# A change to a kernel

A Trainium2 kernel in raw Bass. Each change is traced through the code before it is run; then its result is given, and at the end why.

## The inputs

From the reference program:

~~~python
D_MODEL = 1024
BATCH = 1
SEQ = 512
DEPTH = 2
GRID_W = 64
CTX_LEN = 256
HEAD_DIM = 64
MIX_HALF = D_MODEL // 2
N_MOD = 9
D_FF = ((8 * D_MODEL // 3 + 127) // 128) * 128
EPS = 1e-6
ROPE_THETA = 10000.0
NEG = -1e30
N_EVEN = (DEPTH + 1) // 2
N_ODD = DEPTH // 2
A_HEADS = MIX_HALF // HEAD_DIM
A_KV_HEADS = A_HEADS // 4
WINDOW = 128
A_BLOCK = 128
A_W = A_HEADS * HEAD_DIM
A_KV = A_KV_HEADS * HEAD_DIM
B_GROUPS = MIX_HALF // HEAD_DIM
B_CHUNK = 128
B_W = B_GROUPS * HEAD_DIM
EVEN_SPLIT = [A_W, A_W + A_KV, A_W + 2 * A_KV, A_W + 2 * A_KV + B_W]
EVEN_IN = A_W + 2 * A_KV + 2 * B_W
EVEN_MIX = A_W + B_W
POOL_WINDOWS = (2, 4, 8, 16)
C_GROUPS = len(POOL_WINDOWS)
C_W = MIX_HALF
C_GROUP_W = C_W // C_GROUPS
D_HEADS = MIX_HALF // HEAD_DIM
D_W = D_HEADS * HEAD_DIM
NA_ROWS = 8
NA_COLS = 16
ODD_SPLIT = [C_W, C_W + D_W, C_W + 2 * D_W]
ODD_IN = C_W + 3 * D_W
ODD_MIX = C_W + D_W
DEPTH_2 = 1
HEAD_DIM_2 = 128
DN_HEADS = D_MODEL // 256
CONV_WIDTH = 4
CHUNK = 64
def setup_inputs(seed=0):
    out = dict(first_inputs(seed))
    for name, value in second_inputs(seed + 1).items():
        if name != "x":
            out[name + "_2"] = value
    return out
def setup_inputs(seed=0):
    import zlib
    import numpy as np
    out = dict(_drawn_inputs(seed))
    spreads = {}
    factors = {'ctx': 2.836,
     'a_q_gain': 8.0,
     'a_k_gain': 8.0,
     'a_sink': 8.0,
     'b_v_gain': 7.67,
     'b_bias': 3.44,
     'c_scale': 2.851,
     'd_q_gain': 8.0,
     'd_k_gain': 8.0,
     'd_rpb': 8.0,
     'norm_w_2': 5.685,
     'dn_dt_bias_2': 8.0,
     'dn_norm_w_2': 8.0,
     'q_norm_w_2': 8.0,
     'k_norm_w_2': 8.0}
    for name, (base, spread) in spreads.items():
        noise = np.random.default_rng([zlib.crc32(name.encode()), seed]).standard_normal(out[name].shape)
        drawn = base * np.exp(spread * noise) if base else spread * noise
        out[name] = jnp.asarray(drawn.astype(out[name].dtype))
    for name, factor in factors.items():
        out[name] = (out[name] * factor).astype(out[name].dtype)
    return out
~~~

## The kernel

This version passes the check below. Parts that the changes do not touch are left out, as marked.

~~~python
import concourse.bass as bass
from concourse import mybir
import numpy as np
from contextlib import ExitStack
P = 128
D = 1024
KD = D // P
TX, TC = 512, 256
T = TX + TC
DFF = 2816
NJ = DFF // P
PARTS = ((0, 8), (8, 7), (15, 7))
EPS = 1e-6
NEG = -1e30
NMOD = 9
WMAX = KD * P
NRAW, NW, AHEAD = 4, 3, 2
ADA_TILES = 144
ADA_START = 16
ADA_FFN = 64
NBA = 8
class Steps:
    def __init__(self, sem, order):
        self.sem, self.order = sem, list(order)
    def at(self, tile, name):
        return tile // 2 * len(self.order) + self.order.index((tile % 2, name)) + 1
class Stage:
    def __init__(self, name, tiles, chunks, tokens):
        self.name, self.tiles, self.chunks, self.tokens = name, tiles, chunks, tokens
        self.n = []
class Tile:
    def __init__(self, n, stage, k):
        self.n, self.stage, self.k = n, stage, k
        self.words = stage.chunks * P if stage.name != "ada" else 2 * 512
        self.slot, self.free = None, None
def plan():
    stages = []
# ... lines 38 to 54 left out
    def add(stage):
        tile = Tile(len(tiles), stage, len(stage.n))
        stage.n.append(tile.n)
        tiles.append(tile)
# ... lines 59 to 70 left out
def build(nc, t):
    f32, f32r = mybir.dt.float32, mybir.dt.float32r
    ALU, ACT, AX = mybir.AluOpType, mybir.ActivationFunctionType, mybir.AxisListType
    STAGES = plan()
    ST = {s.name: s for s in STAGES}
    TILES, ADA = stream(STAGES)
    NTILES = len(TILES)
    PROD = [x for x in TILES if x.stage is not ADA]
    ctx = ExitStack()
    with ctx:
        place = {"at": (nc.sbuf_base + 63) // 64 * 64}
        def region(size):
            a = place["at"]
            place["at"] = a + (size + 63) // 64 * 64
            return a
        def sb(name, at, shape, dt=f32):
            return nc.alloc_sbuf_tensor_at(name, [P] + list(shape), dt, offset=at)
        def words(*shape):
            return 4 * int(np.prod(shape))
        H_AT = region(words(KD, T))
        ZH_AT = region(words(KD, T))
        ZL_AT = region(words(KD, T))
        RAW_AT = region(words(NRAW, WMAX))
        WH_AT = region(words(NW, WMAX))
        WL_AT = region(words(NW, WMAX))
        R_SIZE = 24 * words(T)
        R_AT = region(R_SIZE)
        SCR_AT = region(words(4, T))
        def small(name, shape, dt=f32):
            return sb(name, region(words(*shape)), shape, dt)
# ... lines 101 to 113 left out
        mod = small("mod", [2, NMOD, KD, 2])
        amul = small("amul", [2, 3, KD, 2])
        ngain = small("ngain", [2, 3, KD])
        eps_c = small("eps_c", [4])
        scc = small("scc", [KD, 2])
        scc4 = sb("scc4", region(words(KD, 4)), [KD, 4], f32r)
        sel4 = small("sel4", [2])
        adarow = small("adarow", [2, 512])
        adab = small("adab", [2, NMOD * KD])
        csc = small("csc", [KD, 2])
        cols = small("cols", [64])
        ncol = small("ncol", [T // P])
        nmx = small("nmx", [4])
        rsum = small("rsum", [4])
        esink = small("esink", [4])
        rinv = small("rinv", [4])
        dncol = small("dncol", [13, 16])
        psum = ctx.enter_context(nc.psum_tensor("psum", [P, 4096], f32))
        assert place["at"] <= nc.sbuf_usable_end, place["at"]
        AQ, AK, BV, DQ, DK, CS, NW2, DNW, QN, KN, SINK = 0, 1, 2, 6, 7, 8, 12, 20, 21, 24, 27
        NHID = max(n for _, n in PARTS)
        hidh = sb("hidh", R_AT, [NHID, T], f32r)
        hidl = sb("hidl", R_AT + words(NHID, T), [NHID, T], f32r)
        xin = sb("xin", ZH_AT, [6, D])
        ev = sb("ev", R_AT, [15, T])
        e2 = R_AT + words(15, T)
        vdup = sb("vdup", e2, [6, 2, 2, 64])
        wst = sb("wst", e2 + words(6, 256), [8, P])
        bbias = sb("bbias", e2 + words(6, 256) + words(8, P), [4, P])
        e3 = e2 + words(6, 256) + words(8, P) + words(4, P)
        ropea = sb("ropea", e3, [2, TX])
        vvt = sb("vvt", e3, [6, 512])
        assert e3 + words(6, 512) <= R_AT + R_SIZE
        ev_s = sb("ev_s", R_AT + words(7, T), [3, 640])
        ev_pt = sb("ev_pt", R_AT + words(7, T) + words(3, 640), [2, 640])
        ev_mask = sb("ev_mask", R_AT + words(7, T) + words(5, 640), [640])
        ox = sb("ox", R_AT, [8, TX])
        okv = sb("okv", R_AT + words(8, TX), [8, T])
        o2 = R_AT + words(8, TX) + words(8, T)
        ovt = sb("ovt", o2, [6, 512])
        nbias = sb("nbias", o2 + words(6, 512), [2, 1024])
        o3 = o2 + words(6, 512) + words(2, 1024)
        od_s = sb("od_s", SCR_AT, [3, T])
        od_pt = sb("od_pt", o3, [2, T])
        assert o3 + words(4, T) <= R_AT + R_SIZE
        PADP = TX + 16
        pa = sb("pa", o3, [3, PADP])
        pcnt = sb("pcnt", SCR_AT, [4, TX])
        wpool = sb("wpool", o3 + words(3, PADP), [4, P])
        assert 3 * PADP + 4 * P <= 4 * T
        DW = TX + 4
        dn = sb("dn", R_AT, [12, DW])
        d2 = R_AT + words(12, DW)
        dz = sb("dz", d2, [4, TX])
        d3 = d2 + words(4, TX)
        names = ["vb", "kbe", "ke", "et", "lt", "at_", "tt", "uu", "xx", "uc", "wt", "vn", "qe"]
        dnbs = [{}, {}]
        for i, n_ in enumerate(names):
            dnbs[0][n_] = sb("dn0_" + n_, d3 + words(i, 512), [4, P])
        d4 = d3 + words(len(names), 512)
        state = sb("state", d4, [3, 4, P])
        d5 = d4 + words(3, 512)
        assert d5 <= R_AT + R_SIZE, (d5 - R_AT)
        dmask = sb("dmask", SCR_AT, [9, P])
        wconv = sb("wconv", SCR_AT + words(9, P), [12, 4])
        wba = sb("wba", SCR_AT + words(9, P) + words(48), [KD, NBA])
        wbah = sb("wbah", SCR_AT + words(9, P) + words(48 + 64), [KD, NBA], f32r)
        wbal = sb("wbal", SCR_AT + words(9, P) + words(48 + 128), [KD, NBA], f32r)
        cacc = sb("cacc", SCR_AT + words(9, P) + words(48 + 192), [2, TX])
        beside = [sb(f"beside{i}", at, [KD, T]) for i, at in enumerate((H_AT, ZH_AT, ZL_AT))]
        rooms = [b[:, c:c + 4, TX + i:TX + i + P] for b in beside for c in (0, 4) for i in (0, P)]
        rooms.append(sb("dn1_last", d5, [4, P])[:])
        assert d5 + words(512) <= R_AT + R_SIZE
        for n_, room in zip(names, rooms):
            dnbs[1][n_] = room
        dsq = sb("dsq", d3, [2, TX])
        drr = sb("drr", d3 + words(2, TX), [2, TX])
        odnh = sb("odnh", R_AT, [4, TX], f32r)
        odnl = sb("odnl", R_AT + words(4, TX), [4, TX], f32r)
        sw = R_AT + words(8, TX)
        sx = sb("sx", sw, [9, TX])
        s2 = sw + words(9, TX)
        svt = sb("svt", s2, [3, 4, P])
        sw_s = sb("sw_s", s2 + words(12, P), [2, 1280])
        sw_pt = sb("sw_pt", s2 + words(12, P) + words(2, 1280), [2, 1280])
        s3 = s2 + words(12, P) + words(4, 1280)
        oswa = sb("oswa", s3, [4, TX])
        assert s3 + words(4, TX) <= R_AT + R_SIZE
        smask = sb("smask", SCR_AT, [10, P])
        ropeb = sb("ropeb", SCR_AT + words(10, P), [2, TX])
        osh = sb("osh", sw, [4, TX], f32r)
        osl = sb("osl", sw + words(4, TX), [4, TX], f32r)
        gt = sb("gt", sw + words(8, TX), [16, TX])
        outb = sb("outb", sw, [4, D])
        szt = sb("szt", s2 + words(12, P), [4, TX])
        made = {}
        def S(name):
            if name not in made:
                made[name] = ctx.enter_context(nc.semaphore(name))
            return made[name]
        raw_loaded = [S(f"raw_loaded{c}") for c in range(NRAW)]
        w_hi, w_lo, tile_done, drained = S("w_hi"), S("w_lo"), S("tile_done"), S("drained")
        silu_done = S("silu_done")
        DR, SILU = {}, {}
        for i, tile in enumerate(PROD):
            tile.slot = i % 2
            if "_up" in tile.stage.name and tile.k % 2 == 0:
                SILU[tile.n] = len(SILU) + 1
            else:
                DR[tile.n] = len(DR) + 1
            if i >= 2:
                last = PROD[i - 2].n
                tile.free = (silu_done, SILU[last]) if last in SILU else (drained, DR[last])
        ADA_BEFORE, waiting = {}, []
        for tile in TILES[ADA_START:]:
            if tile.stage is ADA:
                waiting.append(tile.n)
            else:
                ADA_BEFORE[tile.n], waiting = waiting, []
        def done(n):
            return n + 1
        def all_drained(stage):
            return DR[stage.n[-1]]
        def acc(n, tokens):
            s = TILES[n].slot
            return psum[:, s * 1024:s * 1024 + tokens]
        def segs(tokens):
            return [(0, TX)] if tokens == TX else [(0, TX), (TX, T)]
        def load_tiles(sp, src):
            for tile in TILES:
                n = tile.n
                if n >= NRAW:
                    sp.wait_ge(w_lo, done(n - NRAW))
                sp.dma_start(raw[:, n % NRAW, 0:tile.words], src(tile)).then_inc(raw_loaded[n % NRAW], 16)
        def split_hi(act, n):
            if n >= NTILES:
                return
            w = TILES[n].words
            act.wait_ge(raw_loaded[n % NRAW], n // NRAW * 16 + 16)
            if n >= NW:
                act.wait_ge(tile_done, done(n - NW))
            nc.scalar.activation(wh[:, n % NW, 0:w], raw[:, n % NRAW, 0:w], ACT.Copy).then_inc(w_hi, 1)
        def split_lo(dve, n):
            if n >= NTILES:
                return
            w = TILES[n].words
            dve.wait_ge(w_hi, n + 1)
            nc.vector.tensor_tensor(wl[:, n % NW, 0:w], raw[:, n % NRAW, 0:w], wh[:, n % NW, 0:w],
                                    ALU.subtract).then_inc(w_lo, 1)
        def products(pe, stage, xh, xl, chunk_ready=None, then=None):
            def chunk(n, q):
                at = TILES[n].slot * 1024
                for j, (w, x) in enumerate(((wh, xh), (wh, xl), (wl, xh))):
                    for s, e in segs(stage.tokens):
                        last = nc.tensor.matmul(
                            psum[:, at + s:at + e],
                            w[:, n % NW, q * P:(q + 1) * P], x[:, q, s:e],
                            start=(q == 0 and j == 0), stop=(q == stage.chunks - 1 and j == 2))
                return last
            def weights(n):
                pe.wait_ge(w_lo, n + 1)
                if TILES[n].free:
                    pe.wait_ge(*TILES[n].free)
            first = 0
            if chunk_ready and not stage.name.endswith("down"):
                first = 2
                pair = stage.n[0:2]
                for n in pair:
                    weights(n)
                for q in range(stage.chunks):
                    chunk_ready(q)
                    for n in pair:
                        last = chunk(n, q)
                        if q == stage.chunks - 1:
                            last.then_inc(tile_done, 1)
            for k in range(first, stage.tiles):
                n = stage.n[k]
                for m in ADA_BEFORE[n]:
                    ada_pe(pe, m)
                weights(n)
                for q in range(stage.chunks):
                    last = chunk(n, q)
                last.then_inc(tile_done, 1)
                if then:
                    then(k)
        def act_tiles(act, stage, use=None):
            for k, n in enumerate(stage.n):
                for m in ADA_BEFORE[n]:
                    ada_act(act, m)
                split_hi(act, n + AHEAD)
                if use:
                    use(n, k)
        def dve_tiles(dve, stage, use):
            for k, n in enumerate(stage.n):
                for m in ADA_BEFORE[n]:
                    ada_dve(dve, m)
                split_lo(dve, n + AHEAD)
                use(n, k)
        def drain_to(dve, stage, dst, lead=0, then=None):
            def use(n, k):
                dve.wait_ge(tile_done, done(n))
                nc.vector.tensor_copy(dst[:, k, lead:lead + stage.tokens], acc(n, stage.tokens)).then_inc(drained, 1)
                if then:
                    then(n, k)
            dve_tiles(dve, stage, use)
        def drain_residual(dve, stage, gate, norm=None):
            def use(n, k):
                dve.wait_ge(tile_done, done(n))
                for g, (s, e) in enumerate(segs(stage.tokens)):
                    a = acc(n, T)[:, s:e]
                    col = gate(k, g)
                    if col is None:
                        last = nc.vector.tensor_tensor(h[:, k, s:e], a, h[:, k, s:e], ALU.add)
                    else:
                        last = nc.vector.scalar_tensor_tensor(h[:, k, s:e], a, col, h[:, k, s:e],
                                                              ALU.mult, ALU.add)
                last.then_inc(drained, 1)
                if norm is not None and k >= 1:
                    add_squares(dve, norm, k - 1, stage.tokens)
            dve_tiles(dve, stage, use)
            if norm is not None:
                add_squares(dve, norm, KD - 1, stage.tokens)
        n_sq, n_add, n_sum, n_sd, n_r, n_t, n_zf, n_hi, n_z = [S(x) for x in
            ("norm_sq", "norm_added", "norm_sum", "norm_sd", "norm_r", "norm_t", "norm_zf", "norm_hi", "norm_z")]
        n_spr, mod_done = S("norm_spread"), S("mod_done")
        SQ_ALL = 2
        NPS, NSUM, MT, ADA_ACC = 2048, 3072, 2816, 3072
        def square(act, k, c, tokens):
            if c >= 2:
                act.wait_ge(n_add, KD * k + c - 1)
            nc.scalar.activation(scr[:, c % 2, 0:tokens], h[:, c, 0:tokens], ACT.Square).then_inc(n_sq, 1)
        def squares_of(act, k, stage):
            def use(n, c):
                act.wait_ge(drained, DR[n])
                square(act, k, c, stage.tokens)
            return use
        def add_squares(dve, k, c, tokens):
            dve.wait_ge(n_sq, KD * k + c + 1)
            s = scr[:, SQ_ALL, 0:tokens]
            if c == 0:
                nc.vector.tensor_copy(s, scr[:, 0, 0:tokens]).then_inc(n_add, 1)
            else:
                dve.wait_ge(n_add, KD * k + c)
                nc.vector.tensor_tensor(s, s, scr[:, c % 2, 0:tokens], ALU.add).then_inc(n_add, 1)
        def norm_pe(pe, k, tokens):
            pe.wait_ge(n_add, KD * (k + 1))
            for a in range(tokens // P):
                last = nc.tensor.matmul(psum[:, NSUM + a:NSUM + a + 1], scr[:, SQ_ALL, a * P:(a + 1) * P],
                                        ones[:, 0:1], start=True, stop=True)
            last.then_inc(n_sum, 1)
            pe.wait_ge(n_r, k + 1)
            for a in range(tokens // P):
                last = nc.tensor.matmul(psum[:, NPS + a * P:NPS + (a + 1) * P],
                                        ncol[:, a:a + 1].to_broadcast([P, P]), ident[:], start=True, stop=True)
            last.then_inc(n_spr, 1)
        MOD_OF_NORM = {0: 4, 1: 10, 2: 16, 3: 22, 4: 28, 5: 34}
        def norm_act(act, k, tokens, scale, bias):
            act.wait_ge(n_sum, k + 1)
            nc.scalar.activation(ncol[:, 0:tokens // P], psum[:, NSUM:NSUM + tokens // P], ACT.Sqrt,
                                 bias=eps_c[:, 0:1], scale=1.0 / D).then_inc(n_sd, 1)
            if k in MOD_OF_NORM:
                act.wait_ge(mod_done, MOD_OF_NORM[k])
            for c in range(KD):
                act.wait_ge(n_t, KD * k + c + 1)
                for g, (s, e) in enumerate(segs(tokens)):
                    last = nc.scalar.activation(scr[:, c % 2, s:e], scr[:, c % 2, s:e], ACT.Identity,
                                                bias=bias(c, g), scale=scale(c, g))
                last.then_inc(n_zf, 1)
                act.wait_ge(n_zf, KD * k + c + 1)
                nc.scalar.activation(zh[:, c, 0:tokens], scr[:, c % 2, 0:tokens], ACT.Copy).then_inc(n_hi, 1)
        def norm_dve(dve, k, tokens):
            factors = psum[:, NPS:NPS + tokens]
            dve.wait_ge(n_sd, k + 1)
            nc.vector.reciprocal(ncol[:, 0:tokens // P], ncol[:, 0:tokens // P]).then_inc(n_r, 1)
            dve.wait_ge(n_spr, k + 1)
            def scaled(c):
                nc.vector.tensor_tensor(scr[:, c % 2, 0:tokens], h[:, c, 0:tokens],
                                        factors, ALU.mult).then_inc(n_t, 1)
            scaled(0)
            scaled(1)
            for c in range(KD):
                dve.wait_ge(n_hi, KD * k + c + 1)
                nc.vector.tensor_tensor(zl[:, c, 0:tokens], scr[:, c % 2, 0:tokens],
                                        zh[:, c, 0:tokens], ALU.subtract).then_inc(n_z, 1)
                if c + 2 < KD:
                    dve.wait_ge(n_z, KD * k + c + 1)
                    scaled(c + 2)
        def after_norm(pe, k):
            return lambda q: pe.wait_ge(n_z, KD * k + q + 1)
        hid_hi, hid_done = S("hid_hi"), S("hid_done")
        NORM_OF_FFN = [0, 2, 3, 5]
        NORM_OF_MIX = {0: 1, 1: 4}
        def modcol(layer, kind):
            return lambda c, g: mod[:, layer, kind, c, g:g + 1]
        def mulcol(layer, s):
            return lambda c, g: amul[:, layer, s, c, g:g + 1]
        def ffn_parts(f):
            return [(ST[f"ffn{f}_up{i}"], ST[f"ffn{f}_down{i}"], f * NJ + at) for i, (at, _) in enumerate(PARTS)]
        def ffn_pe(pe, f):
            k = NORM_OF_FFN[f]
            norm_pe(pe, k, ffn_parts(f)[0][0].tokens)
            for up, down, pairs in ffn_parts(f):
                products(pe, up, zh, zl, after_norm(pe, k) if pairs == f * NJ else None)
                pe.wait_ge(hid_done, pairs + up.tiles // 2)
                products(pe, down, hidh, hidl)
        def ffn_act(act, f):
            k, layer, s = NORM_OF_FFN[f], f // 2, 2 * (f % 2)
            tok = ffn_parts(f)[0][0].tokens
            norm_act(act, k, tok, mulcol(layer, s), modcol(layer, 3 * s))
            for up, down, pairs in ffn_parts(f):
                def silu(n, j):
                    if j % 2 == 0:
                        act.wait_ge(tile_done, done(n))
                        nc.scalar.activation(scr[:, j // 2 % 2, 0:tok], acc(n, tok), ACT.Silu).then_inc(silu_done, 1)
                act_tiles(act, up, silu)
                act_tiles(act, down, squares_of(act, k + 1, down) if down.name.endswith("2") else None)
        def ffn_dve(dve, f):
            k, layer, s = NORM_OF_FFN[f], f // 2, 2 * (f % 2)
            tok = ffn_parts(f)[0][0].tokens
            norm_dve(dve, k, tok)
            for up, down, pairs in ffn_parts(f):
                def hidden(n, j):
                    if j % 2 == 0:
                        return
                    jj, b = j // 2, j // 2 % 2
                    p = scr[:, 2 + b, 0:tok]
                    dve.wait_ge(tile_done, done(n))
                    dve.wait_ge(silu_done, pairs + jj + 1)
                    nc.vector.tensor_tensor(p, scr[:, b, 0:tok], acc(n, tok), ALU.mult).then_inc(drained, 1)
                    dve.wait_ge(drained, DR[n])
                    nc.vector.tensor_copy(hidh[:, jj, 0:tok], p).then_inc(hid_hi, 1)
                    dve.wait_ge(hid_hi, pairs + jj + 1)
                    nc.vector.tensor_tensor(hidl[:, jj, 0:tok], p, hidh[:, jj, 0:tok],
                                            ALU.subtract).then_inc(hid_done, 1)
                dve_tiles(dve, up, hidden)
# ... lines 449 to 451 left out
        def bc(ap, shape):
            return ap.unsqueeze(2).to_broadcast(shape)
        def mid(ap, n):
            return ap.unsqueeze(1).to_broadcast([P, n, ap.shape[-1]])
        chain = {}
        def link(eng, name, ins):
            chain[name] = chain.get(name, 0) + 1
            ins.then_inc(S(name + "_chain"), 1)
            eng.wait_ge(S(name + "_chain"), chain[name])
# ... lines 461 to 469 left out
        ADA_ORDER = [(0, b) for b in (0, 2, 1, 3)] + [(0, b) for b in range(4, 18)] + [(1, b) for b in range(18)]
        ADA_ENDS = (ADA_START, ADA_START + ADA_FFN, ADA_TILES)
        def ada_block(j, lag):
            if j + 1 in ADA_ENDS:
                return j // 4
            b = j // 4 - 1
            return b if j % 4 == lag and 4 * b + 4 not in (0,) + ADA_ENDS else None
        def ada_pe(pe, n):
            j = TILES[n].k
            b = j // 4
            pe.wait_ge(w_lo, n + 1)
            if j % 4 == 0 and b >= 2:
                pe.wait_ge(ada_row, b - 1)
            at = ADA_ACC + b % 2 * 512
            for c in range(2):
                for i, w in enumerate((wh, wl)):
                    last = nc.tensor.matmul(psum[0:4, at:at + 512], scc4[:, j % 4 * 2 + c, :],
                                            w[:, n % NW, c * 512:(c + 1) * 512],
                                            start=(j % 4 == 0 and c == 0 and i == 0),
# ... lines 489 to 500 left out
        def ada_act(act, n):
            split_hi(act, n + AHEAD)
            b = ada_block(TILES[n].k, 0)
            if b is not None:
                act.wait_ge(tile_done, done(ADA.n[4 * b + 3]))
                if b >= 2:
                    act.wait_ge(ada_tr, b - 1)
                at = ADA_ACC + b % 2 * 512
                nc.scalar.activation(adarow[0:4, b % 2, :], psum[0:4, at:at + 512], ACT.Copy).then_inc(ada_row, 1)
        def ada_dve(dve, n):
            split_lo(dve, n + AHEAD)
            b = ada_block(TILES[n].k, 2)
            if b is not None:
                layer, col = ADA_ORDER[b]
# ... lines 515 to 529 left out
        def start_sp(sp):
            for dst, src in first_loads:
                sp.dma_start(dst[:], t[src]).then_inc(first_in, 16)
        def start_pool(pool):
            pool.dma_start(xin[:], t["xin"]).then_inc(misc, 16)
            for dst, src in const_loads:
                pool.dma_start(dst[:], t[src]).then_inc(consts, 16)
            for c in range(KD):
                pool.wait_ge(n_sq, c + 1)
                s = scr[:, SQ_ALL, :]
                if c == 0:
                    nc.gpsimd.tensor_copy(s, scr[:, 0, :]).then_inc(n_add, 1)
                else:
                    pool.wait_ge(n_add, c)
                    nc.gpsimd.tensor_tensor(s, s, scr[:, c % 2, :], ALU.add).then_inc(n_add, 1)
        def wait_consts(eng):
            eng.wait_ge(consts, 16 * len(const_loads))
        def start_pe(pe):
            def transpose_rows(a):
                if a >= 2:
                    pe.wait_ge(x_cp, a - 1)
                for c in range(KD):
                    last = nc.tensor.transpose(psum[:, a % 2 * 1024 + c * P:a % 2 * 1024 + (c + 1) * P],
                                               xin[:, a, c * P:(c + 1) * P], ident[:])
                last.then_inc(x_tr, 1)
# ... lines 555 to 585 left out
        def start_dve(dve):
            dve.wait_ge(scc_hi, 1)
            nc.vector.tensor_tensor(scc4[:, :, 2:4], scc[:], scc4[:, :, 0:2], ALU.subtract).then_inc(scc_lo, 1)
            for n in range(AHEAD):
                split_lo(dve, n)
            wait_consts(dve)
            for j in range(ADA_START):
                ada_dve(dve, ADA.n[j])
# ... lines 594 to 596 left out
            def __init__(self, src, tokens, gain, rope):
                self.src, self.tokens, self.gain, self.rope = src, tokens, gain, rope
        class Group:
            def __init__(self, number, items, width, mean, sq, rr, early):
                self.number, self.items, self.width, self.mean, self.sq, self.rr = number, items, width, mean, sq, rr
                self.early = early
                self.sums, self.spreads, self.rots = (512, (1536, 3584), (2560, 512)) if early else \
                    (0, (1024, 3072), (2048, 2560))
                self.heads = P // width
                at = 0
                for it in items:
                    it.at = at
                    at += it.tokens // P * self.heads
                self.total = at
            def pick(self):
                return sel64[:, 18:20] if self.width == 64 else sel128[:, 18:19]
            def factors(self, it, a):
                if self.heads == 2:
                    return self.sq[:, it.k % 2, a * P:(a + 1) * P]
                return self.rr[:, 0, it.at + a:it.at + a + 1].to_broadcast([P, P])
        groups, counts = {}, {"k": 0, "r": 0}
        hn_rep = S("head_repeated")
        def group(name, items, width, mean, sq, rr, early=0):
            for it in items:
                it.k, it.r = counts["k"], counts["r"]
                counts["k"] += 1
                counts["r"] += it.rope is not None
            groups[name] = Group(len(groups), items, width, mean, sq, rr, early)
        def spread_at(gr, it):
            c = gr.spreads[it.k % 2]
            return psum[:, c:c + it.tokens]
        def rot_at(gr, it):
            return psum[:, gr.rots[it.r % 2]:gr.rots[it.r % 2] + TX]
        def head_sums(pe, gr, i):
            it = gr.items[i]
            pe.wait_ge(hn_sq, it.k + 1)
            for a in range(it.tokens // P):
                c = gr.sums + it.at + a * gr.heads
                last = nc.tensor.matmul(psum[:, c:c + gr.heads], gr.sq[:, it.k % 2, a * P:(a + 1) * P], gr.pick(),
                                        start=True, stop=True)
            last.then_inc(hn_mm, 1)
        def head_spread(pe, gr, i):
            it = gr.items[i]
            if gr.heads == 2:
                pe.wait_ge(hn_rep, it.k + 1)
            else:
                pe.wait_ge(hn_r, gr.number + 1)
            if i >= 2:
                pe.wait_ge(hn_n, it.k - 1)
            for a in range(it.tokens // P):
                last = nc.tensor.matmul(spread_at(gr, it)[:, a * P:(a + 1) * P], gr.factors(it, a), ident[:],
                                        start=True, stop=True)
            last.then_inc(hn_bc, 1)
# ... lines 650 to 652 left out
            def rotate(it):
                if it.rope is None:
                    return
                pe.wait_ge(hn_n, it.k + 1)
                if it.r >= 2:
                    pe.wait_ge(hn_tmp, it.r - 1)
                nc.tensor.matmul(rot_at(gr, it), it.rope[0][:], it.src[:, 0:TX], start=True, stop=True)\
                    .then_inc(hn_rot, 1)
# ... lines 661 to 669 left out
        def head_square(act, gr, i):
            it = gr.items[i]
            if i >= 2:
                act.wait_ge(hn_mm, it.k - 1)
            nc.scalar.activation(gr.sq[:, it.k % 2, 0:it.tokens], it.src, ACT.Square).then_inc(hn_sq, 1)
        def head_roots(act, gr):
            act.wait_ge(hn_mm, gr.items[-1].k + 1)
            nc.scalar.activation(gr.rr[:, 0, 0:gr.total], psum[:, gr.sums:gr.sums + gr.total], ACT.Sqrt,
                                 bias=eps_c[:, 0:1], scale=gr.mean).then_inc(hn_sd, 1)
        def heads_act(act, name, squared=0):
# ... lines 680 to 684 left out
            if gr.heads == 2:
                act.wait_ge(hn_r, gr.number + 1)
                for i, it in enumerate(gr.items):
# ... lines 688 to 690 left out
                    nc.scalar.activation(gr.sq[:, it.k % 2, 0:it.tokens].rearrange("p (n d) -> p n d", n=n),
                                         gr.rr[:, 0, it.at:it.at + n].unsqueeze(2).to_broadcast([P, n, 64]),
                                         ACT.Copy).then_inc(hn_rep, 1)
        def head_reciprocals(dve, gr):
            dve.wait_ge(hn_sd, gr.number + 1)
            nc.vector.reciprocal(gr.rr[:, 0, 0:gr.total], gr.rr[:, 0, 0:gr.total]).then_inc(hn_r, 1)
        def head_norm(dve, gr, i):
            it = gr.items[i]
            dve.wait_ge(hn_bc, it.k + 1)
            nc.vector.scalar_tensor_tensor(it.src, it.src, it.gain, spread_at(gr, it), ALU.mult, ALU.mult)\
                .then_inc(hn_n, 1)
# ... lines 702 to 704 left out
            def rope(it):
                if it.rope is None:
                    return
                _, cos, sin = it.rope
                x, part = it.src[:, 0:TX], gr.rr[:, 1, 0:TX]
                dve.wait_ge(hn_rot, it.r + 1)
                if it.r:
                    dve.wait_ge(hn_f, it.r)
                nc.vector.tensor_tensor(part, rot_at(gr, it), sin, ALU.mult).then_inc(hn_tmp, 1)
                link(dve, "dve", nc.vector.tensor_tensor(x, x, cos, ALU.mult))
                dve.wait_ge(hn_tmp, it.r + 1)
                nc.vector.tensor_tensor(x, x, part, ALU.add).then_inc(hn_f, 1)
# ... lines 717 to 727 left out
        def after_heads(eng, name):
            it = groups[name].items[-1]
            eng.wait_ge(hn_n, it.k + 1)
            if it.r + (it.rope is not None):
                eng.wait_ge(hn_f, it.r + (it.rope is not None))
# ... lines 733 to 754 left out
        class Unit:
            def __init__(self, keys, segs, vals, out, scale, s, pt, c0=0, sink=None, before=None):
                self.keys, self.segs, self.vals, self.out, self.scale = keys, segs, vals, out, scale
                self.s, self.pt, self.c0, self.sink, self.before = s, pt, c0, sink, before
            def scores(self, c, w):
                return psum[:, self.s0 + c:self.s0 + c + w]
            def probs(self, c, w):
                return self.s[:, self.i % (self.lag + 1), c:c + w]
            def output(self):
                return psum[:, O0 + self.u % 2 * 512:O0 + self.u % 2 * 512 + P]
        units = {}
        total = {"u": 0}
        def add_units(name, us, lag=2):
            for i, u in enumerate(us):
                u.u, u.i, u.lag = total["u"], i, lag
                u.s0, u.pt0 = (i % 2 * 1024, 2048) if lag == 2 else (0, 1536)
                total["u"] += 1
            units[name] = us
# ... lines 773 to 825 left out
        def att_dve(dve, name, hi_before):
            us = units[name]
            lag = us[0].lag
            def scale_scores(u):
# ... lines 830 to 833 left out
                if u.before:
                    u.before(dve)
                for n, (c, cw, m) in enumerate(u.segs):
                    if m is None:
                        ins = nc.vector.tensor_scalar(u.probs(c, cw), u.scores(c, cw), u.scale, None, ALU.mult)
# ... lines 839 to 849 left out
            def divide(u):
                w, k = len(u.vals) * P, u.u % 4
                dve.wait_ge(at_e, u.u + 1)
                if u.sink is not None:
                    link(dve, "dve", nc.vector.tensor_tensor(rsum[:, k:k + 1], rsum[:, k:k + 1],
                                                             esink[:, k:k + 1], ALU.add))
                link(dve, "dve", nc.vector.reciprocal(rinv[:, k:k + 1], rsum[:, k:k + 1]))
                nc.vector.tensor_scalar(u.probs(u.c0, w), u.probs(u.c0, w), rinv[:, k:k + 1], None,
                                        ALU.mult).then_inc(at_p, 1)
# ... lines 859 to 876 left out
        EI, EO = ST["ev_in"], ST["ev_out"]
        def even_pool(pool):
            pool.wait_ge(tile_done, done(EI.n[0] - 1))
            pool.dma_start(ropea[:], t["c_ropea"]).then_inc(ev_loaded, 16)
            pool.dma_start(wst[:], t["wst"]).then_inc(ev_loaded, 16)
            pool.dma_start(bbias[:], t["bbias"]).then_inc(ev_loaded, 16)
            pool.wait_ge(cat_lo, 6)
            pool.dma_start(ev_mask[:], t["c_ev_mask"]).then_inc(ev_mask_in, 16)
        def ev_units():
            us = []
            for hd in range(8):
# ... lines 888 to 892 left out
                def val(tile):
                    return vdup[:, tile, g].rearrange("p a d -> p (a d)")
                for n in range(6):
                    s = slice(n * P, (n + 1) * P)
                    out = (r, zh[r, hd // 2, s], zl[r, hd // 2, s])
                    if n < 4:
# ... lines 899 to 905 left out
                        w = len(tiles) * P
                        us.append(Unit(keys=keys, c0=c0, segs=[(c0, w, ev_mask[:, c0:c0 + w])],
                                            scale=0.125, vals=[val(x) for x in tiles], sink=sink,
                                            out=out, s=ev_s, pt=ev_pt))
                    else:
                        us.append(Unit(keys=[(q[:, s], k[:, TX:T], 0, 256)], segs=[(0, 256, None)],
                                            scale=0.125, vals=[val(4), val(5)], sink=sink, out=out,
                                            s=ev_s, pt=ev_pt))
            return us
        add_units("even", ev_units())
        NU_EVEN = total["u"]
# ... lines 917 to 1001 left out
        OX, OKV, OO = ST["od_in_x"], ST["od_in_kv"], ST["od_out"]
# ... lines 1003 to 1006 left out
        def od_units():
            us = []
            for hd in range(8):
                r = slice(hd % 2 * 64, hd % 2 * 64 + 64)
                m = hd // 2
                for n in range(4):
# ... lines 1013 to 1017 left out
                        def before(dve, hd=hd):
                            dve.wait_ge(nb_in[hd % 2], 16 * (hd // 2 + 1))
                    us.append(Unit(keys=[(q, okv[r, m, 0:TX], 0, TX), (q, okv[r, m, TX:T], TX, TC)],
                                        segs=[(0, TX, nbias[:, hd % 2, off:off + TX]), (TX, TC, None)],
                                        scale=0.125, before=before, s=od_s, pt=od_pt,
                                        vals=[ovt[:, a, m * P:(m + 1) * P] for a in range(6)],
                                        out=(r, zh[r, 4 + m, s], zl[r, 4 + m, s])))
            return us
        GW, NA_R = 64, 8
        add_units("odd", od_units())
        NU_ODD = total["u"]
        def odd_pool(pool):
            pool.wait_ge(n_z, KD * 5)
            pool.wait_ge(tile_done, done(OX.n[0] - 1))
            pool.dma_start(wpool[:], t["wpool"]).then_inc(od_loaded, 16)
            pool.dma_start(pcnt[:], t["c_pcnt"]).then_inc(od_loaded, 16)
            for hd in range(8):
                if hd >= 2:
                    pool.wait_ge(at_s, NU_EVEN + 4 * (hd - 1))
                pool.dma_start(nbias[:, hd % 2, :], t["nbias"][hd]).then_inc(nb_in[hd % 2], 16)
# ... lines 1038 to 1061 left out
        def odd_act(act):
            norm_act(act, 4, T, mulcol(1, 1), modcol(1, 3))
            act_tiles(act, OX)
            act_tiles(act, OKV)
            for g in range(4):
                act.wait_ge(pool_mm, g + 1)
                nc.scalar.activation(zh[:, g, 0:TX], psum[:, g * 512:g * 512 + TX], ACT.Copy,
                                     scale=cols[:, CS + g:CS + g + 1]).then_inc(pool_hi, 1)
            act.wait_ge(pool_lo, 4)
            heads_act(act, "odd")
            att_act(act, "odd")
            act_tiles(act, OO, squares_of(act, 5, OO))
# ... lines 1074 to 1102 left out
            def pool_out(g):
                dve.wait_ge(pool_hi, g + 1)
                nc.vector.scalar_tensor_tensor(zl[:, g, 0:TX], psum[:, g * 512:g * 512 + TX],
                                               cols[:, CS + g:CS + g + 1], zh[:, g, 0:TX],
                                               ALU.mult, ALU.subtract).then_inc(pool_lo, 1)
# ... lines 1108 to 1113 left out
        DI, DZ = ST["dn_in"], ST["dn_z"]
# ... lines 1115 to 1120 left out
        ALOG, DTB = 35, 39
        BETA, SPX, SPM, SPE, GG, EAL, NAB = 0, 1, 2, 3, 4, 5, 6
        SM = 7
        LV = range(1, 6)
# ... lines 1125 to 1138 left out
        def bank(b, n=512):
            return psum[:, b * 512:b * 512 + n]
        def bank4(b):
            return bank(b).rearrange("p (h n) -> p h n", h=4)
        def dn_pool(pool):
            pool.wait_ge(n_z, KD * 7)
            pool.dma_start(dmask[:], t["c_dmask"]).then_inc(dn_loaded, 16)
            pool.dma_start(wconv[:], t["wconv"]).then_inc(dn_loaded, 16)
            pool.dma_start(wba[:], t["wba"]).then_inc(dn_loaded, 16)
        MASKT, CUM, BLK = dmask[:, 0, :], dmask[:, 1, :], dmask[:, 2, :]
        def waiter(eng):
            return lambda steps, name, a: eng.wait_ge(steps.sem, steps.at(a, name))
        def dn_head_pe(pe, a):
            w, buf = waiter(pe), dnbs[a % 2]
# ... lines 1153 to 1220 left out
        UW_BANKS = ((6, 7), (2, 5))
        PAIRS = ((0, 1), (2, 3))
# ... lines 1223 to 1238 left out
            def update(a, half):
                w(dd, f"v{half}", a)
                r = slice(64 * half, 64 * half + 64)
                for hd in range(4):
                    last = nc.tensor.matmul(bank4(1 + 3 * half)[:, hd], dnbs[a % 2]["ke"][r, hd],
                                            dnbs[a % 2]["vn"][r, hd], start=True, stop=True)
                last.then_inc(dp.sem, 1)
            def output(a):
                buf = dnbs[a % 2]
                for hd in range(4):
                    o = bank4(6 + a % 2)[:, hd]
                    nc.tensor.matmul(o, buf["vn"][:, hd], buf["at_"][:, hd], start=True, stop=False)
                    for half in range(2):
                        c = slice(64 * half, 64 * half + 64)
                        last = nc.tensor.matmul(o[:, c], state[:, (2 * a + half) % 3, hd], buf["qe"][:, hd, c],
                                                start=False, stop=half == 1)
                last.then_inc(dp.sem, 1)
# ... lines 1256 to 1268 left out
            def run(out, in_, f=ACT.Copy, **kw):
                nc.scalar.activation(out, in_, f, **kw).then_inc(da.sem, 1)
# ... lines 1271 to 1298 left out
        def dn_pair_dve(dve, pair):
# ... lines 1300 to 1302 left out
            def done(ins, name, a):
                ins.then_inc(dd.sem, 1)
                dve.wait_ge(dd.sem, dd.at(a, name))
            for a in pair:
                nc.vector.tensor_copy(dnbs[a % 2]["xx"][:], bc(dncol[:, GG, a * 4:a * 4 + 4], full))
# ... lines 1308 to 1366 left out
        def dn_pe(pe):
# ... lines 1368 to 1371 left out
            def spread_two(k):
                if k >= 1:
                    head_spread(pe, qk, 2 * k - 2)
                    head_spread(pe, qk, 2 * k - 1)
# ... lines 1376 to 1391 left out
            for pair in PAIRS:
# ... lines 1393 to 1395 left out
                dn_state_pe(pe, pair)
            pe.wait_ge(dd.sem, dd.at(3, "s1"))
            pe.wait_ge(da.sem, da.at(3, "o"))
            heads_pe(pe, "dn_o")
        def dn_act(act):
            norm_act(act, 6, TX, lambda c, g: cols[:, NW2 + c:NW2 + c + 1], lambda c, g: eps_c[:, 2:3])
            def conv_silu(m):
                act.wait_ge(conv_d, m + 1)
                nc.scalar.activation(dn[:, m, 4:DW], cacc[:, m % 2, :], ACT.Silu).then_inc(conv_s, 1)
            qk = groups["dn_qk"]
            def chunk_done(n, k):
                if k:
                    conv_silu(k - 1)
                if 1 <= k <= 8:
                    act.wait_ge(conv_s, k)
                    head_square(act, qk, k - 1)
# ... lines 1412 to 1414 left out
            def last_chunk(n, k):
                if k == 0:
                    conv_silu(11)
                    head_roots(act, qk)
# ... lines 1419 to 1433 left out
            for pair in PAIRS:
                dn_pair_act(act, pair)
            act.wait_ge(da.sem, da.at(3, "o"))
            heads_act(act, "dn_o")
            act.wait_ge(dn_fin, 1)
            nc.scalar.activation(odnh[:], dz[:], ACT.Copy).then_inc(dn_hi, 1)
        sp_s, sp_d = S("softplus_act"), S("softplus_dve")
        def dn_dve(dve):
# ... lines 1442 to 1462 left out
            def norm_two(n, k):
                if k == 0:
                    head_reciprocals(dve, qk)
                else:
                    head_norm(dve, qk, 2 * k - 2)
                    head_norm(dve, qk, 2 * k - 1)
# ... lines 1469 to 1485 left out
            for pair in PAIRS:
                dn_pair_dve(dve, pair)
            dve.wait_ge(da.sem, da.at(3, "o"))
            heads_dve(dve, "dn_o")
            after_heads(dve, "dn_o")
# ... lines 1491 to 1495 left out
        SW = [ST[f"swa{hd}_in"] for hd in range(4)]
        sw_loaded, svt_tr, svt_cp = S("sw_loaded"), S("swv_transposed"), S("swv_copied")
        def sw_units(hd):
            us = []
            for n in (1, 3, 2, 0):
# ... lines 1501 to 1512 left out
                for g in (1, 2):
                    e = 2 + 4 * g
                    sg.append(((n0 + (g - 1) * (n + 1)) * P, (n + 1) * P,
                               smask[:, e - n - 1:e, :].rearrange("p a n -> p (a n)")))
                us.append(Unit(keys=keys, segs=sg, scale=float(P) ** -0.5, s=sw_s, pt=sw_pt,
                                    vals=[svt[:, g, a, :] for g, a in blocks],
                                    out=(slice(0, P), oswa[:, hd, s])))
# ... lines 1520 to 1522 left out
        def swa_pool(pool):
            pool.wait_ge(dn_lo, 1)
            pool.dma_start(smask[:], t["c_smask"]).then_inc(sw_loaded, 16)
            pool.dma_start(ropeb[:], t["c_ropeb"]).then_inc(sw_loaded, 16)
# ... lines 1527 to 1530 left out
                def along(k):
                    if 1 <= k <= 6:
                        head_sums(pe, gr, k - 1)
                    if k == 7:
                        head_spread(pe, gr, 0)
                        head_spread(pe, gr, 1)
# ... lines 1537 to 1553 left out
                def squares(n, k):
                    if k < 6:
                        act.wait_ge(drained, DR[n])
                        head_square(act, gr, k)
                    if k == 6:
                        head_roots(act, gr)
# ... lines 1560 to 1569 left out
                def along(n, k):
                    if k == 6:
                        head_reciprocals(dve, gr)
                    if k == 7:
                        head_norm(dve, gr, 0)
                        head_norm(dve, gr, 1)
# ... lines 1576 to 1579 left out
        SZ, GA, BD, BS, OU = ST["swa_z"], ST["gates"], ST["br_dn"], ST["br_swa"], ST["out"]
# ... lines 1581 to 1590 left out
            def transpose_chunk(c):
                pe.wait_ge(drained, DR[OU.n[c]])
                if c == 4:
                    pe.wait_ge(o_cp, 4)
                for a in range(4):
                    last = nc.tensor.transpose(
                        psum[:, a * 1024 + 512 + c % 4 * P:a * 1024 + 512 + (c % 4 + 1) * P],
                        h[:, c, a * P:(a + 1) * P], ident[:])
                    if c % 4 == 3:
                        last.then_inc(o_tr, 1)
# ... lines 1601 to 1603 left out
            def z_silu_of(n, k):
                act.wait_ge(drained, DR[n])
                nc.scalar.activation(szt[:, k], szt[:, k], ACT.Silu).then_inc(sz_silu, 1)
# ... lines 1607 to 1609 left out
            def sigmoid_of(n, k):
                act.wait_ge(drained, DR[n])
                nc.scalar.activation(gt[:, k], gt[:, k], ACT.Sigmoid).then_inc(g_sig, 1)
            act_tiles(act, GA, sigmoid_of)
            act_tiles(act, BD)
            def upper(n, k):
                act.wait_ge(mg_d, k + 1)
                nc.scalar.activation(zh[:, k, 0:TX], gt[:, k, :], ACT.Copy).then_inc(mg_hi, 1)
            act_tiles(act, BS, upper)
            def copy_rows(half):
                for a in range(4):
                    act.wait_ge(o_tr, 4 * half + a + 1)
                    nc.scalar.activation(outb[:, a, half * 512:half * 512 + 512],
                                         psum[:, a * 1024 + 512:a * 1024 + 1024], ACT.Copy).then_inc(o_cp, 1)
            act_tiles(act, OU, lambda n, k: copy_rows(0) if k == 5 else None)
            copy_rows(1)
        def tail_dve(dve):
# ... lines 1627 to 1634 left out
            def gate_dn(n, k):
                dve.wait_ge(tile_done, done(n))
                nc.vector.tensor_tensor(gt[:, k, :], acc(n, TX), gt[:, k, :], ALU.mult).then_inc(drained, 1)
            dve_tiles(dve, BD, gate_dn)
            def gate_swa(n, k):
                dve.wait_ge(tile_done, done(n))
                nc.vector.tensor_tensor(gt[:, 8 + k, :], acc(n, TX), gt[:, 8 + k, :], ALU.mult)\
                    .then_inc(drained, 1)
                dve.wait_ge(drained, DR[n])
                nc.vector.tensor_tensor(gt[:, k, :], gt[:, k, :], gt[:, 8 + k, :], ALU.add).then_inc(mg_d, 1)
                dve.wait_ge(mg_hi, k + 1)
                nc.vector.tensor_tensor(zl[:, k, 0:TX], gt[:, k, :], zh[:, k, 0:TX], ALU.subtract)\
                    .then_inc(mg_lo, 1)
            dve_tiles(dve, BS, gate_swa)
            drain_residual(dve, OU, lambda c, g: None)
        def tail_sp(sp):
            for half in range(2):
                for a in range(4):
                    sp.wait_ge(o_cp, 4 * half + a + 1)
                    sp.dma_start(t["out"][a * P:(a + 1) * P, half * 512:half * 512 + 512],
                                 outb[:, a, half * 512:half * 512 + 512]).then_inc(o_st, 16)
            sp.wait_ge(o_st, 8 * 16)
# ... lines 1657 to 1663 left out
            def source(tile):
                name, k = tile.stage.name, tile.k
                if name.startswith("ffn"):
                    f, i = int(name[3]), int(name[-1])
                    return t["wup"][f][2 * PARTS[i][0] + k] if "_up" in name else t[f"wdn{i}"][f][k]
                if name.startswith("od_in"):
                    return t["od_in"][k + (8 if name == "od_in_kv" else 0)]
                if name.startswith("swa") and name.endswith("_in"):
                    return t["w2_sw"][int(name[3])][k]
                return sources[name][k]
# ... lines 1674 to 1676 left out
        def _(pool):
            start_pool(pool)
            even_pool(pool)
            odd_pool(pool)
            dn_pool(pool)
            swa_pool(pool)
        @block.scalar
        def _(act):
            start_act(act)
            ffn_act(act, 0)
            even_act(act)
            ffn_act(act, 1)
            ffn_act(act, 2)
            odd_act(act)
            ffn_act(act, 3)
            dn_act(act)
            swa_act(act)
            tail_act(act)
        @block.vector
        def _(dve):
            start_dve(dve)
            ffn_dve(dve, 0)
            even_dve(dve)
            ffn_dve(dve, 1)
            ffn_dve(dve, 2)
            odd_dve(dve)
            ffn_dve(dve, 3)
            dn_dve(dve)
            swa_dve(dve)
            tail_dve(dve)
        @block.tensor
        def _(pe):
            start_pe(pe)
            ffn_pe(pe, 0)
            even_pe(pe)
            ffn_pe(pe, 1)
            ffn_pe(pe, 2)
            odd_pe(pe)
            ffn_pe(pe, 3)
            dn_pe(pe)
            swa_pe(pe)
            tail_pe(pe)
def shape_constants():
# ... lines 1720 to 1726 left out
    def partners(heads, half):
        w = np.zeros((P, P), f)
        for first in heads:
            for m in range(half):
                w[first + m + half, first + m] = -1.0
                w[first + m, first + m + half] = 1.0
        return w
    c["c_perm_a"] = partners(range(0, P, 32), 16)
    c["c_perm_b"] = partners([0], 16)
    c["c_eps"] = np.tile(np.array([EPS, 1.0, 0.0, 0.0], f), (P, 1))
# ... lines 1737 to 1752 left out
    def neg(valid):
        return np.where(valid, f(0), f(NEG)).astype(f)
# ... lines 1755 to 1772 left out
def tiles(w, chunks):
    k, n = w.shape
    return np.ascontiguousarray(w.reshape(chunks, P, n // P, P).transpose(2, 1, 0, 3).reshape(n // P, P, chunks * P))
def lay_out(inp):
# ... lines 1777 to 1787 left out
    a["wup"] = np.ascontiguousarray(up.reshape(4, 2 * NJ, P, D))
    for i, (at, pairs) in enumerate(PARTS):
        a[f"wdn{i}"] = np.stack([tiles(w[at * P:(at + pairs) * P], pairs) for w in wd])
    w = f["ev_w_in"][0]
    k0, k1 = w[:, 512:576], w[:, 576:640]
# ... lines 1793 to 1818 left out
    def down(v):
        return np.asarray(v).reshape(-1, P).T
    def wide(v):
        return np.broadcast_to(np.asarray(v).reshape(1, -1), (P, np.asarray(v).size))
    cols = [np.tile(f["a_q_gain"][0], 2)[:, None], np.tile(f["a_k_gain"][0], 2)[:, None],
            down(f["b_v_gain"][0]), np.tile(f["d_q_gain"][0], 2)[:, None], np.tile(f["d_k_gain"][0], 2)[:, None],
# ... lines 1825 to 1830 left out
def kernel(**inputs):
    import concourse.bacc as bacc
    from concourse.bass_utils import run_bass_kernel_spmd
    arrays = lay_out(inputs)
    nc = bacc.Bacc("TRN2", target_bir_lowering=False, num_devices=1)
    t = {k: nc.dram_tensor("in_" + k, v.shape, mybir.dt.from_np(v.dtype), kind="ExternalInput").ap()
         for k, v in arrays.items()}
    t["out"] = nc.dram_tensor("out_x", (TX, D), mybir.dt.float32, kind="ExternalOutput").ap()
    build(nc, t)
    r = run_bass_kernel_spmd(nc, [{"in_" + k: v for k, v in arrays.items()}], core_ids=[0])
    return np.asarray(r.results[0]["out_x"]).reshape(1, TX, D)
~~~

## The check

Each version is built for the chip and then run in the instruction-level simulator with its race detector on. The run must end, and the outputs must be finite and agree with the reference within bounds. A version can fail by a data race, a semaphore race, a deadlock, NaN or inf, wrong values, a read of memory that it has not written, or a refusal by the build. The simulator fills memory that was never written with NaN and refuses most reads of bytes that still belong to an earlier tile.

## Change 1, to the kernel above

~~~diff
--- before.py
+++ after.py
@@ -236,7 +236,12 @@
             return DR[stage.n[-1]]
         def acc(n, tokens):
             s = TILES[n].slot
-            return psum[:, s * 1024:s * 1024 + tokens]
+            at = s * 1024 + origin(tokens)
+            return psum[:, at:at + tokens]
+        def origin(tokens):
+            return 512 - T // 2 if tokens == T else 0
+        def halves(tokens):
+            return [(0, TX)] if tokens == TX else [(0, T // 2), (T // 2, T)]
         def segs(tokens):
             return [(0, TX)] if tokens == TX else [(0, TX), (TX, T)]
         def load_tiles(sp, src):
@@ -262,9 +267,9 @@
                                     ALU.subtract).then_inc(w_lo, 1)
         def products(pe, stage, xh, xl, chunk_ready=None, then=None):
             def chunk(n, q):
-                at = TILES[n].slot * 1024
+                at = TILES[n].slot * 1024 + origin(stage.tokens)
                 for j, (w, x) in enumerate(((wh, xh), (wh, xl), (wl, xh))):
-                    for s, e in segs(stage.tokens):
+                    for s, e in halves(stage.tokens):
                         last = nc.tensor.matmul(
                             psum[:, at + s:at + e],
                             w[:, n % NW, q * P:(q + 1) * P], x[:, q, s:e],
~~~

### Trace

1. Hunks in order.
   - Hunk 1: `acc` moves its PSUM window to `s * 1024 + origin(tokens)`. The new `origin` gives 512 - 384 = 128 for T = 768 and 0 for TX = 512. The new `halves` gives (0,384),(384,768) for T, and (0,512) for TX.
   - Hunk 2: `products` writes at `TILES[n].slot * 1024 + origin(stage.tokens)` and iterates over `halves(stage.tokens)`.
   - No semaphore, SBUF buffer or pool changes. The PSUM banks touched are 0-3. `segs` stays for the drains and norms.

2. Matmul legality with T tokens. Slot 0 writes 128..512 (bank 0) and 512..896 (bank 1). Slot 1 writes 1152..1536 (bank 2) and 1536..1920 (bank 3). Each output is 384 fp32 inside one bank. The Trainium skill's PSUM page limits one matmul output to one bank and says `first_mm` clears the whole bank's bits. Each half has its own bank, so `start=(q == 0 and j == 0)` on the second half does not disturb the first. The moving slices 0:384 and 384:768 cover x. This closes.

3. T readers. `drain_to` reads `acc(n, stage.tokens)`, `silu` reads `acc(n, tok)` and `hidden` reads `acc(n, tok)`. All take origin 128 for T and 0 for TX, matching the writer. For T stages `drain_residual` takes `acc(n, T)[:, s:e]` with segs (0,512),(512,768), so psum 128..640 and 640..896. Together these equal the written window. Gate columns still split at token 512. Closed for T stages.

4. Do the T windows now hit other users? The old footprint was 0..768 and the new one is 128..896, in the same banks. NPS starts at 2048, and ADA_ACC and NSUM at 3072, outside slots 0 and 1. The free waits `(drained, DR[last])` and `(silu_done, ...)` are unchanged. The printed lines show no clash.

5. What does `drain_residual` do for a TX stage? Its line is `a = acc(n, T)[:, s:e]`, with literal T, not `stage.tokens`. With segs(TX) = [(0,512)], slot 0 reads psum 128..640, while `products` with origin(512) = 0 wrote 0..512. Slot 1 reads 1152..1664 while 1024..1536 was written. Before the change both bases were slot*1024, so literal T did no harm. Now columns 0..383 of h receive tokens 128..511 of the product, and columns 384..511 receive whatever sits in bank 1 or 3.

6. Is any residual stage TX? `plan` is left out. For OU, however, `mg_hi` and `mg_lo` fill only `zh[:, k, 0:TX]` and `zl[:, k, 0:TX]`, norm 6 runs on TX, and the output has TX rows. `transpose_chunk` also writes `psum[:, a * 1024 + 512 ...]`, bank 1 for a=0 and bank 3 for a=1, which a T product in OU would overlap. So OU uses TX. `drain_residual(dve, OU, lambda c, g: None)` takes the bad path with certainty. OO's inputs are likewise written only on 0:TX (`pool_out`, `out=(r, zh[r, 4 + m, s], ...)` for n in range(4)), so it and ffn3's downs probably take it earlier. There the read of bank 1 or 3 meets only older finite scores, giving silent wrong numbers.

7. Ordering in OU. PE runs `transpose_chunk(c)` after `pe.wait_ge(drained, DR[OU.n[c]])`, which covers drain c and the drains before it, but no later drain. For chunk 0 the transposes write 512..640 (a=0) and 1536..1664 (a=1). DVE's drain of a later tile waits only for `tile_done` and now reads 512..640 or 1536..1664.
   - The calling lines are left out. Suppose chunk 0 follows product k, k ≥ 1. Product k waits for drain k-2 through `tile.free`, so drain k is ordered with nothing in the transpose.
   - If every transpose came after product 7, drain 7 would still be unordered against chunk 0.
   - The bytes are the same for chunks 0 and 4, and for other chunks the bank is the same. The PSUM page calls a TensorE write with a VectorE read on one bank and quadrant a collision.
   
   Before the change the drain read only banks 0 or 2, so these engines never met.

8. Remaining places. `copy_rows` on ACT reads 512..1024 of each a after `o_tr`, which covers the transposes. For half 0 it runs at k == 5, when DVE may still drain tiles 4 and 5, now touching banks 1 and 3. That is a second bank conflict from the same line. `gate_dn` and `gate_swa` use `acc(n, TX)`, origin 0, and match. No wait or count was changed, so no deadlock appears. Banks 1 and 3 were written by attention and earlier products, so no NaN source appears.

9. Weighing. Two faults come from `acc(n, T)` under TX tokens: shifted residual values, judged only when outputs are compared at the end, and an unordered DVE read against PE transposes in banks 1 and 3, met during the run under the race detector. The race holds for any placement of the hidden transpose calls considered. The forecast is a data race, with wrong values as the alternative.

Verdict before the run: it fails with a data race (chance of passing: 3 in 100).

### Result

The version failed with a data race.

~~~text
PsumBankConflict: PSUM bank conflict (core 0): DVE READ(psum) and the earlier PE WRITE(psum) both use PSUM bank 1, partitions 0-31, and nothing orders them: the earlier instruction is PE instruction #18117 and engine DVE is only synchronized with PE instructions through #18116.
Prior Instruction I-30156 :  PE Matmult wait:S[drained]>=320 out=[dt.float32@psum_set+512:[[4096, 128], [1, 128]]] in=[dt.float32@ident_56_set:[[128, 128], [1, 128]], dt.float32@h_49_set:[[6144, 128], [1, 128]]] start_tensor_calc=True stop_tensor_calc=True is_transpose=True tile_size=(128, 128) tile_position=(0, 0) 
Current Instruction I-10016 : DVE TensorTensor wait:S[tile_done]>=553 out=[dt.float32@h_49_set+768:[[6144, 128], [1, 512]]] in=[dt.float32@psum_set+128:[[4096, 128], [1, 512]], dt.float32@h_49_set+768:[[6144, 128], [1, 512]]] op=AluOpType.add  update:S[drained]++1
~~~

## Trying a fix

Steps 5 to 7 found this fault. The DVE read at `psum_set+128`, 512 wide, into `h_49_set+768` is the drain of OU's tile 1; it reaches bank 1, where the PE transpose writes `psum_set+512`. The repair must make `drain_residual` use the writer's origin, `stage.tokens`.

~~~diff
--- before.py
+++ after.py
@@ -326,5 +326,5 @@
                 dve.wait_ge(tile_done, done(n))
                 for g, (s, e) in enumerate(segs(stage.tokens)):
-                    a = acc(n, T)[:, s:e]
+                    a = acc(n, stage.tokens)[:, s:e]
                     col = gate(k, g)
                     if col is None:
~~~

With TX tokens the drain reads 0..512 or 1024..1536, exactly what `products` wrote, and stays off the transposes' banks 1 and 3. T stages still read the full window from 128 or 1152. No wait or count changes. The remaining risk is a left-out reader that addresses a T product from the old base; the printed readers all go through `acc`, so a pass is likely. Chance of passing: 93 in 100.

The patched version passed the check.

The run confirms that reading each TX drain at the origin that `products` uses removes the conflict, and that the outputs then agree within bounds. The patch cures the fault: it adds no wait, and both `origin` and `halves` stay, so nothing of the change is given up. The printed lines show no other place to mend. The left-out readers passed with it; the patched version was not run on a chip.

## Why change 1 failed

The deciding rule is in the message and in the Trainium skill's PSUM page: two engines on one bank and quadrant need ordering, whatever columns they use.

In the kernel before the change the same literal `T` stood, but the base was `s * 1024`. A TX drain then read only banks 0 or 2, while the transposes write banks 1, 3, 5 and 7.

A chip would be harmed: the shifted window is wrong by arithmetic alone, and by the PSUM page, if the two accesses overlap in time, the collision raises an error and colliding reads mostly return wrong data (not run).

The trace in hindsight. The forecast was right. Step 7 decided it, building on step 5's window and step 6's finding that OU is TX; for OU these hold.

Step 7 assumed that the hidden call follows product k ≥ 1. The message settles it: the transpose it names is the PE instruction directly after the last one that the wait of drain 1 covers.

Steps 6 and 8 rest partly on a guess: that OO and ffn3 are TX, and that banks 1 and 3 hold finite leftovers. The second fault (shifted values) and step 8's ACT against DVE conflict were not run to a report. The patched version has neither, since its OU drains read at origin 0, in banks 0 or 2 only.

To carry over. When a change makes a buffer's base depend on a size argument, check every caller for a size that differs from the writer's, such as a literal maximum sliced afterwards. Then recount which PSUM banks the shifted read touches against other engines' waits.
